# A change to a kernel

A Trainium2 kernel in raw Bass. Each change is traced through the code before it is run; then its result is given, and at the end why.

## The inputs

From the reference program:

~~~python
D_MODEL = 2048
BATCH = 1
SEQ = 256
DEPTH = 2
CHUNK = 64
N_MIXERS = 2
Q_BLOCK = 128
MLA_HEADS = 16
QK_NOPE = 128
QK_ROPE = 64
V_HEAD = 128
Q_LORA = 512
KV_LORA = 512
ROPE_THETA = 10000.0
MLA_QK = QK_NOPE + QK_ROPE
MLA_WIDTH = MLA_HEADS * V_HEAD
MLA_IN = Q_LORA + KV_LORA + QK_ROPE + MLA_WIDTH
ML_HEADS = 8
ML_QK = 128
ML_V = 256
ML_QK_WIDTH = ML_HEADS * ML_QK
ML_WIDTH = ML_HEADS * ML_V
CONV_W = 4
ML_IN = 2 * ML_QK_WIDTH + 2 * ML_WIDTH + 2 * ML_HEADS + ML_WIDTH
ALPHA = (2 * DEPTH) ** 0.25
BETA = (8 * DEPTH) ** -0.25
EPS = 1e-6
DEPTH_2 = 1
HEAD_DIM = 64
N_MIXERS_2 = 4
GROUP_WIDTH = D_MODEL // N_MIXERS_2
N_HEADS = GROUP_WIDTH // HEAD_DIM
NSA_KV_HEADS = 2
NSA_GQA = N_HEADS // NSA_KV_HEADS
CMP_LEN = 32
CMP_STRIDE = 16
SLC_LEN = 64
SLC_TOP = 16
WINDOW = 512
FORCE_BONUS = 1.0e3
N_BUCKETS = 32
MAX_DISTANCE = 1024
CONV_W_2 = 3
CHUNK_2 = 128
D_FF = -(-8 * D_MODEL // (3 * 256)) * 256
NEG_INF = -1.0e30
A_Q_COLS = N_HEADS * HEAD_DIM
def setup_inputs(seed=0):
    out = dict(first_inputs(seed))
    for name, value in second_inputs(seed + 1).items():
        if name != "x":
            out[name + "_2"] = value
    return out
def setup_inputs(seed=0):
    import zlib
    import numpy as np
    out = dict(_drawn_inputs(seed))
    spreads = {}
    factors = {'mla_q_norm': 8.0,
     'mla_kv_norm': 8.0,
     'ml_conv_b': 8.0,
     'ml_head_norm': 8.0,
     'q_gain_2': 4.564,
     'k_gain_2': 6.325}
    for name, (base, spread) in spreads.items():
        noise = np.random.default_rng([zlib.crc32(name.encode()), seed]).standard_normal(out[name].shape)
        drawn = base * np.exp(spread * noise) if base else spread * noise
        out[name] = __import__('jax').numpy.asarray(drawn.astype(out[name].dtype))
    for name, factor in factors.items():
        out[name] = (out[name] * factor).astype(out[name].dtype)
    return out
~~~

## The kernel

This version passes the check below. Parts that the changes do not touch are left out, as marked.

~~~python
import itertools
from contextlib import ExitStack
import numpy as np
import concourse.bass as bass
from concourse import mybir
F32 = mybir.dt.float32
I32 = mybir.dt.int32
FR = mybir.dt.float32r
BF = mybir.dt.bfloat16
ALU = mybir.AluOpType
ACT = mybir.ActivationFunctionType
AX = mybir.AxisListType.X
T = 256
DM = 2048
# ... lines 15 to 17 left out
HCOLS = 1024
# ... lines 19 to 23 left out
KO = 4
AHEAD = 4
UW = T + 2
def tile_order(n_blocks, nk, groups):
    order, b0 = [], 0
    for n in groups:
        order += [(b, k) for k in range(nk) for b in range(b0, b0 + n)]
        b0 += n
    return order + [(b, k) for b in range(b0, n_blocks) for k in range(nk)]
def weight_tiles():
    tiles = []
    def t_blocks(src, blocks, rows, ko=0, row0=0):
        for b, k in tile_order(len(blocks), rows // 128, ko if isinstance(ko, tuple) else (ko,)):
            tiles.append((src, row0 + k * 128, blocks[b], "w"))
    def r(a, n):
        return list(range(a, a + n))
    t_blocks("mla_w_in", [r(128 * b, 128) for b in range(8)] + [r(1024, 64) * 2], DM, KO)
    t_blocks("mla_w_in", [r(1088 + 128 * b, 128) for b in range(16)], DM)
    for g in range(4):
        t_blocks("mla_w_qb", [[192 * (4 * g + i) + 128 + 32 * half + j for i in range(4) for j in range(32)]
                              for half in range(2)], 512)
        t_blocks("mla_w_qb", [r(192 * (4 * g + i), 128) for i in range(4)], 512)
# ... lines 46 to 52 stand in the diff
    t_blocks("ml_w_in", [r(6160 + 128 * b, 128) for b in range(16)], DM)
    t_blocks("ml_w_out", [r(128 * b, 128) for b in range(16)], DM, KO)
    kv = 512
    t_blocks("w_in_2", [r(64 * i, 64) + r(64 * (4 + i), 64) for i in range(4)] +
             [r(kv + 128 * i, 128) for i in (0, 1, 2, 4)], DM, (AHEAD, 4))
    t_blocks("w_in_2", [r(kv + 128 * 3, 128) + r(kv + 128 * 5, 128) + r(1280, 24)], DM)
# ... lines 59 to 68 stand in the diff
            tiles.append(("cmp_w2_2", 0, [0], "bd"))
            tiles.append(("cmp_w2_2", 1, [0], "bd"))
    t_blocks("w_in_2", [r(c0 + 128 * b, 128) for b in range(4)], DM)
    t_blocks("w_in_2", [r(c0 + 512, 512)], DM)
    t_blocks("w_in_2", [r(b0 + 128 * b, 128) for b in range(12)], DM)
    t_blocks("w_out_2", [r(128 * b, 128) for b in range(16)], DM, KO)
    for half in range(2):
# ... lines 76 to 78 left out
        for b, k in tile_order(len(blocks), 16, (0 if half else KO,)):
            tiles.append((blocks[b][0], k * 128, blocks[b][1], "w"))
        t_blocks("w_ffn_down_2", [r(128 * b, 128) for b in range(16)], 128 * FFN_HALF, KO,
                 128 * FFN_HALF * half)
    return tiles
def tile_width(t):
    return 128 if t[3] == "bd" else len(t[2])
def pack_tiles(tiles):
    places, kinds, c = [], [tiles[0][3]], 0
    for t in tiles:
        w = tile_width(t)
        if c + w > HCOLS or t[3] != kinds[-1]:
            kinds.append(t[3])
            c = 0
        places.append((len(kinds) - 1, c))
        c += w
    if len(kinds) % 2:
        kinds.append("none")
    return places, kinds
def mix_rows():
    rows = []
    for i in range(4):
        rows += list(range(64 * i, 64 * i + 64)) + list(range(64 * (4 + i), 64 * (4 + i) + 64))
    return np.array(list(range(1024, 2048)) + list(range(512, 1024)) + rows)
PCOL = {}
_n = 0
for _name, _w in [("q_norm", 4), ("kv_norm", 4), ("ln_w", 32), ("ln_b", 32), ("conv_w", 64), ("conv_b", 16),
                  ("head_norm", 16), ("norm_mix", 16), ("norm_ffn", 16), ("q_gain", 1), ("k_gain", 1),
                  ("cmp_pos", 64), ("conv2", 12), ("group_gain", 16), ("ib", 1), ("fb", 1), ("table", 8)]:
# ... lines 108 to 123 left out
def constants():
# ... lines 125 to 150 left out
    f = (np.float64(10000.0) ** (-np.arange(0, 64, 2, dtype=np.float64) / 64)).astype(np.float32)
    put("invf", np.tile(f, 4)[:, None])
    put("rowv", (i >= 31)[:, None])
    put("ones", np.ones((128, 128)))
    put("J", np.eye(128)[::-1])
# ... lines 156 to 165 stand in the diff
    def __init__(self):
        self.tiles = weight_tiles()
        self.places, self.kinds = pack_tiles(self.tiles)
        self.n_units = len(self.kinds) // 2
        self.last_tile, self.split_no = {}, {}
        for i, (hf, _) in enumerate(self.places):
            self.last_tile[hf] = i
        for hf, kd in enumerate(self.kinds):
            if kd == "w":
                self.split_no[hf] = len(self.split_no)
        self.half_of = {s: hf for hf, s in self.split_no.items()}
        self.steps, self.now = {}, None
        self.n_tile = self.n_hi = self.loaded = 0
        self.to_load = {u: [kd != "none" for kd in self.kinds[2 * u:2 * u + 2]].count(True)
                        for u in range(self.n_units)}
        self.pe_done, self.lo_done, self.waiting = set(), set(), []
        self.of_tile, self.closes, self.close_count = [], set(), {}
        self.bank_of, self.out_count, self.half_count = {}, {}, {}
        self.outs = {"dve": 0, "act": 0}
        self.big, self.turn, self.taken = [0, 1, 2], 0, set()
        self.half_closed, self.loads_wait = {}, {}
    def section(self, name):
        self.now = self.steps.setdefault(name, [])
    def say(self, what, n=0):
        self.now.append((what, n))
# ... lines 191 to 196 left out
    def next_his(self, upto=None):
        while self.n_hi < (len(self.half_of) if upto is None else upto):
# ... lines 199 to 202 left out
            self.waiting.append((self.n_tile, s))
            self.n_hi += 1
    def los(self, age):
        while self.waiting and self.n_tile - self.waiting[0][0] >= age:
            s = self.waiting.pop(0)[1]
# ... lines 208 to 210 left out
    def tile(self, stage, n, k, what="tile"):
        i = self.n_tile
        self.n_tile += 1
        hf = self.places[i][0]
        self.los(DEFER)
        if self.kinds[hf] == "w" and self.split_no[hf] not in self.lo_done:
            self.los(0)
        self.of_tile.append((stage, n, k))
        self.say(what, i)
        if self.last_tile[hf] == i:
            self.closes.add(i)
            if self.kinds[hf] == "w":
                self.pe_done.add(self.split_no[hf])
            else:
                self.half_empty(hf)
            self.next_his()
        return i
# ... lines 228 to 232 left out
    def out(self, st, n, half=0):
        self.say(st.name + " out", 2 * n + half if st.width else n)
        if st.half:
            self.half_count[st.name, n] = len(self.half_count) + 1
        self.outs[st.by] += 1
        self.out_count[st.name, n, half] = (st.by, self.outs[st.by])
        self.taken.discard(self.bank_of[st.name, n, half])
    def proj(self, st, pre=None, by_k=False):
        due, first, ends = [], [], list(itertools.accumulate(st.groups))
        for n, k in tile_order(st.n, st.nk, st.groups):
            if k == 0:
                self.bank_of[st.name, n, 0] = st.kb[n] if n < st.ko else self.next_bank()
            i = self.tile(st, n, k)
            if k == st.nk - 1:
                self.closes.add(i)
                if n == st.ko - 1 and pre is not None:
                    pre()
                if n >= st.ko:
                    due.append(n)
                elif n + 1 in ends:
# ... lines 253 to 258 stand in the diff
                while due:
                    self.out(st, due.pop(0))
            if n + 1 in ends if by_k and n < st.ko else len(self.of_tile) % 4 == 0 if n < st.ko else k % 4 == 3:
                yield
        while first:
            self.out(st, first.pop(0))
    def proj_tm(self, st, every=4, out=True):
        for n in range(st.n):
            for half in range(2):
                self.bank_of[st.name, n, half] = self.next_bank()
            for k in range(st.nk):
                i = self.tile(st, n, k)
                if k == st.nk - 1:
                    self.closes.add(i)
                if k % every == every - 1 and k < st.nk - 1:
# ... lines 274 to 278 left out
    def pipe(self, n, stages, filler=None, pieces=0, at=(0,)):
        slots, k, done = (n + len(stages) - 1) * len(at), 0, 0
        for step in range(n + len(stages) - 1):
            for s in range(len(stages) - 1, -1, -1):
                if s in at:
# ... lines 284 to 291 left out
    def finish(self):
        assert self.n_tile == len(self.tiles)
        n, split = 0, 0
        for i in range(len(self.tiles)):
            n += i in self.closes
# ... lines 297 to 299 left out
def go(gen, n=None):
    while gen is not None and (n is None or n > 0):
        if next(gen, "end") == "end":
            return
        n = None if n is None else n - 1
def then(*gens):
    for g in gens:
        yield from g
X_PIECES = [(0, 2), (2, 2), (4, 4), (8, 4), (12, 4)]
STAGES = {}
for _s in [Stage("c", 9, 16, "dve", KO), Stage("z", 16, 16, "dve"),
# ... lines 311 to 320 stand in the diff
           Stage("ff0", 44, 16, "dve", KO), Stage("dn0", 16, 22, "dve", KO, half=False),
           Stage("ff1", 44, 16, "dve"), Stage("dn1", 16, 22, "dve", KO, half=False)]:
    STAGES[_s.name] = _s
def plan():
    p = Plan()
    say, st = p.say, STAGES
# ... lines 327 to 358 left out
    def groups():
# ... lines 360 to 366 left out
    def scores(h):
        while h // 4 not in ready:
            go(gr, 1)
        say("scores", h)
    gr = groups()
    while 0 not in ready:
        go(gr, 1)
    say("softmax table")
    wo = p.proj(st["wo0"], by_k=True)
    n_k = 0
    stages = [scores, "max", "exp", "norm", "turn", "turned", "pv", "gate"]
    for step in range(16 + len(stages) - 1):
        for s in range(len(stages) - 1, -1, -1):
# ... lines 380 to 385 left out
                    n_k += 1
            if 0 <= step - s < 16:
                if callable(stages[s]):
                    stages[s](step - s)
# ... lines 390 to 413 stand in the diff
    say("e8")
    say("conv end")
    go(p.proj(st["gates"]))
    vp = p.proj_tm(st["vm"])
    say("gate table")
# ... lines 419 to 421 left out
    say("gate sums")
# ... lines 423 to 434 left out
    say("mz end", 16)
    say("mz end", 17)
    p.section("wo1")
    p.big, p.turn = [0, 1, 2, 3, 5, 6, 7], 0
# ... lines 439 to 449 stand in the diff
    say("rs add", 2)
    go(vs, 1)
    say("rs add", 3)
    say("rs sum")
    go(vs)
# ... lines 455 to 467 stand in the diff
    say("rs")
    go(dp, 1)
    say("rs turn")
    say("p1 scale")
    say("cmp in")
    say("band out")
    go(dp, 1)
    for half in range(2):
# ... lines 476 to 488 left out
    say("cmp gelu")
    dv = p.proj_tm(st["dv"])
    go(dv, 2)
    p.tile("cmp2", 0, 0, "cmp2 tile")
    p.closes.add(p.tile("cmp2", 1, 0, "cmp2 tile"))
    say("cmp out")
    go(dv, 1)
    say("cmp norm")
# ... lines 497 to 500 left out
    def gating():
        yield from p.proj(st["u"])
        yield from p.proj_tm(st["cv"], 1)
        while next(bp, "end") != "end":
            yield
    p.pipe(8, ["d0", "d1", "d2", "d3", "d4", "d5", "d6"], gating(), 38, (0, 3, 5))
# ... lines 507 to 509 left out
    def spatial():
# ... lines 511 to 513 left out
        say("sg stats")
        go(bp, 1)
        yield
        say("sg norm")
# ... lines 518 to 530 left out
    def gn_early():
        say("gn square", 0)
# ... lines 533 to 535 left out
        say("gn square", 1)
# ... lines 537 to 544 left out
    def gn_and_out():
        say("gn square", 2)
# ... lines 547 to 555 left out
        for _ in range(8):
# ... lines 557 to 568 left out
    for half in range(2):
        p.section(f"ff{half}")
        go(p.proj(st[f"ff{half}"], None if half else lambda: say("rs ffn")))
# ... lines 572 to 576 left out
class Chain:
    def __init__(self, eng, sem):
        self.eng, self.sem, self.n = eng, sem, 0
# ... lines 580 to 583 left out
def build(nc, dr, out):
    with ExitStack() as ctx:
        def sem(name):
            return ctx.enter_context(nc.semaphore(name))
        pe, dv, ac, sp = nc.tensor, nc.vector, nc.scalar, nc.sync
        pl = plan()
        top = [nc.sbuf_base + 31 & ~31]
        def sb(name, cols, dt=F32, at=None):
            if at is None:
                at = top[0]
                top[0] += -(-4 * cols // 32) * 32
            return nc.alloc_sbuf_tensor_at(name, [128, cols], dt, offset=at)
# ... lines 596 to 608 left out
        AR = sb("AR", 21504, at=a0_)
        QKN = sb("QKN", 8192, at=xp0)
        posi = sb("posi", T, I32, at=a0_ + 4 * 19456)
        def ar(o, n):
            return AR[:, o:o + n]
        def ar_r(name, o, n):
            return sb(name, n, FR, at=a0_ + 4 * o)
        bank = [ctx.enter_context(nc.psum_tensor(f"bank{i}", [128, 512], F32)) for i in range(8)]
        def blk(t, i, n=1):
            return t[:, i * T:(i + n) * T]
# ... lines 619 to 660 left out
        def ln_parts(layer):
            SQ = LN_SQ[layer]
            return {"D": LN_D[layer], "nmu": SQ[:, 0:256], "dd": SQ[:, 256:512], "rs": SQ[:, 512:768],
                    "mrs": SQ[:, 768:1024], "A": SQ[:, 1024:2048], "B": SQ[:, 2048:3072], "S": SQ[:, 3072:3584],
                    "Q": SQ[:, 3584:4096]}
# ... lines 666 to 733 left out
        s_hi, s_lo, s_proj = sem("s_hi"), sem("s_lo"), sem("s_proj")
        s_half = sem("s_half")
# ... lines 736 to 748 left out
        s_lacc, s_ltot, s_lmu, s_lsh, s_lsq, s_lq, s_lsum, s_lvar, s_lrs = (
            sem("s_ln_" + n) for n in ("acc", "tot", "mu", "sh", "sq", "q", "sum", "var", "rs"))
# ... lines 751 to 754 left out
        s_m0, s_m1, s_m2, s_m4, s_m3, s_m5, s_m6, s_m7c, s_m7, s_m8, s_m9, s_m10 = (
            sem("s_ml_" + n) for n in ("spread", "sc", "dec", "exp", "wt", "pv", "den", "cell", "sq", "sum", "rs", "nm"))
# ... lines 757 to 761 left out
        s_g1, s_g1a, s_g2, s_g3, s_g4, s_g5z, s_g5e, s_g6, s_g7, s_g8 = (
            sem("s_st_" + n) for n in ("sc", "cp", "ln", "log", "tail", "z", "exp", "a", "pv", "out"))
        s_sgel, s_sgst, s_sgrs, s_sgn, s_sgm, s_sgo = (sem("s_sg_" + n) for n in ("gel", "st", "rs", "nm", "mm", "out"))
# ... lines 765 to 770 left out
        s_conv, s_zsl, s_raws, s_us = (sem("s_" + n) for n in ("conv", "zsl", "raws", "us"))
        def outed(name, n, half=0):
            by, count = pl.out_count[name, n, half]
# ... lines 774 to 781 left out
        for i, (st, n, k) in enumerate(pl.of_tile):
# ... lines 783 to 796 left out
        def pe_program():
# ... lines 798 to 823 left out
            def tile(i):
                st, n, k = pl.of_tile[i]
                x = operands(st.name)
                first, last = k == 0, k == st.nk - 1
                if n == st.ahead and ready(st.name, k) is not None:
                    pe.wait_ge(*ready(st.name, k))
                for half in range(2 if st.width else 1):
                    if first:
                        b = pl.bank_of[st.name, n, half]
                        take(b)
                        free[b] = outed(st.name, n, half)
                wh, wl = weights(i)
                if st.width:
                    for half in range(2):
                        o = bank[pl.bank_of[st.name, n, half]][:, 0:st.width]
                        s = slice(half * 128, (half + 1) * 128)
                        mm(o, hi_of(x, k)[:, s], wh, first, False)
                        mm(o, hi_of(x, k)[:, s], wl, False, False)
                        ins = mm(o, lo_of(x, k)[:, s], wh, False, last)
                elif n < st.ahead:
                    layer = ("conv", "p1").index(st.name)
                    if n == 0:
                        pe.wait_ge(s_ul, 17 * layer + k + 2)
                    o, h_ = bank[pl.bank_of[st.name, n, 0]][:, 0:UW], ahead_of(layer, k, 0)
                    mm(o, wh, h_, first, False)
                    mm(o, wh, ahead_of(layer, k, 1), False, False)
                    ins = mm(o, wl, h_, False, last)
                elif st.pair:
                    o = bank[pl.bank_of[st.name, n, 0]][0:wh.shape[1], :]
                    turned = last or not first and (n if n < st.ko else k) % 2
                    if turned:
                        mm(o[:, 0:T], wl, hi_of(x, k), False, False)
                    ins = mm(o, wh, blk(x, 2 * k, 2), first, last)
                    if not turned:
                        ins = mm(o[:, 0:T], wl, hi_of(x, k), False, False)
                else:
                    o = bank[pl.bank_of[st.name, n, 0]][0:wh.shape[1], 0:T]
                    mm(o, wh, hi_of(x, k), first, False)
                    mm(o, wh, lo_of(x, k), False, False)
                    ins = mm(o, wl, hi_of(x, k), False, last)
                if i in pl.closes:
                    ins.then_inc(s_proj, 1)
# ... lines 866 to 896 left out
            for what, n in pl.steps["mla"]:
# ... lines 898 to 900 left out
                elif what == "scores":
                    S = bank[3 + h % 2]
# ... lines 903 to 916 left out
                    mm(S[:, 256:384], uv[0:1, 0:128], uv[0:1, 128:256], False, True).then_inc(s_msc, 1)
# ... lines 918 to 940 left out
            def ln_sums(layer):
                W = ln_parts(layer)
# ... lines 943 to 946 left out
                mm(bank[5][:, T:2 * T], ones, W["Q"][:, 0:T], True, True).then_inc(s_lsum, 1)
# ... lines 948 to 1010 left out
            for what, n in pl.steps["p1"] + pl.steps["d"]:
# ... lines 1012 to 1020 left out
                elif what == "band out":
                    take(5)
                    pe.wait_ge(s_hot, 16)
                    mm(bank[5][0:8, 0:383], P("table", 32), hot[0:32, 0:383], True, True).then_inc(s_band, 1)
# ... lines 1025 to 1066 left out
            for what, h in pl.steps["stick"]:
                if what == "tile":
                    tile(h)
                elif what == "d0":
                    S = bank[3 + h % 2]
# ... lines 1072 to 1076 left out
                    mm(S[:, 256:384], k[:, 128:256], q[:, 128:256], True, True).then_inc(s_g1, 1)
# ... lines 1078 to 1094 left out
            for what, h in pl.steps["nsa"] + pl.steps["wo2"]:
# ... lines 1096 to 1130 left out
                elif what == "a4":
# ... lines 1132 to 1135 left out
                    for s in range(2):
                        B = bank[5 + s]
                        pe.transpose(B[:, 0:128], SY[i][:, s * 128:(s + 1) * 128], ident)
                        pe.transpose(B[:, 128:256], SX[i][:, s * 256:s * 256 + 128], ident)
                        pe.transpose(B[:, 256:384], SX[i][:, s * 256 + 128:s * 256 + 256], ident)
# ... lines 1141 to 1154 left out
            for section in ("ff0", "dn0", "ff1", "dn1"):
                for what, n in pl.steps[section]:
                    if what == "tile":
                        tile(n)
                    elif what == "rs ffn":
# ... lines 1160 to 1163 left out
        def act_program():
# ... lines 1165 to 1177 left out
            def exp_table():
                ac.preload_act_table_set("natural_log_exp_and_others")
# ... lines 1180 to 1183 left out
            for what, n in pl.steps["c"]:
# ... lines 1185 to 1200 left out
                elif what == "angles":
# ... lines 1202 to 1205 left out
                    exp_table()
# ... lines 1207 to 1228 left out
            for what, n in pl.steps["mla"]:
# ... lines 1230 to 1232 left out
                elif what[:2] in ("qr", "qn") and what[3:] == " out":
# ... lines 1234 to 1237 left out
                    to = qr[g % 2][n] if what[:2] == "qr" else blk(QKN, 2 * (4 * g + n))
                    ac.activation(to, bank[pl.bank_of[name, n, 0]][:, 0:T], ACT.Copy).then_inc(s_out["act"], 1)
# ... lines 1240 to 1246 left out
                elif what == "softmax table":
# ... lines 1248 to 1250 left out
                    exp_table()
                elif what == "exp":
                    S, m, p, s = bank[3 + h % 2], mx[h % 2], Pm[h % 4], ss[h % 2]
# ... lines 1254 to 1258 left out
                    ac.activation(p[:, 0:128], S[:, 0:128], ACT.Exp, scale=sc, bias=m[:, 0:1], accum_out=s[:, 0:1])
                    ac.activation(p[:, 128:384], S[:, 128:384], ACT.Exp, scale=sc, bias=m[:, 1:2],
# ... lines 1261 to 1269 left out
            def ln_ahead(layer, n):
                W, name = ln_parts(layer), "ln_w"
                w, b = (P("ln_w")[:, 0:16], P("ln_b")[:, 0:16]) if layer == 0 else (wn, bn)
                part = {5: (0, 4, W["A"]), 8: (4, 4, W["B"]), 11: (8, 4, W["A"]), 13: (12, 2, W["B"][:, 0:512]),
                        14: (14, 1, W["B"][:, 512:768]), 15: (15, 1, W["B"][:, 768:1024])}
# ... lines 1275 to 1280 left out
                if n in part:
                    k0, m, to = part[n]
                    ac.wait_ge(s_lsh, 6 * layer + sorted(part).index(n) + 1)
                    ac.activation(to, blk(LN_D[layer], k0, m), ACT.Square).then_inc(s_lsq, 1)
                for k in {5: (0, 1), 6: (2, 3), 8: (4,), 9: (5, 6, 7), 12: (8, 9), 13: (10, 11), 14: (12, 13),
                          15: (14, 15)}.get(n, ()):
                    ac.activation(ahead_of(layer, k, 0)[:, 0:T], blk(LN_D[layer], k), ACT.Copy,
# ... lines 1288 to 1298 stand in the diff
                if layer:
                    ac.wait_ge(*read_ahead("p1", 2 * g + 1))
                for k in (2 * g, 2 * g + 1):
                    w, b = (pcol("ln_w", k), pcol("ln_b", k)) if layer == 0 else (wn[:, k:k + 1], bn[:, k:k + 1])
                    ac.activation(hi_of(XP, k), blk(D, k), ACT.Identity, scale=w, bias=b)
                    ins = ac.activation(blk(X, k), blk(D, k), ACT.Identity, scale=pcol("ln_w", 16 * layer + k),
                                        bias=pcol("ln_b", 16 * layer + k))
                ins.then_inc(s_lxh, 1)
            def offset_part(name, n, dst):
                layer = ("conv", "p1").index(name)
# ... lines 1309 to 1311 left out
                ac.activation(dst, ln_parts(layer)["mrs"], ACT.Identity, scale=ww[n][:, 0:1],
                              bias=ww[n][:, 1:2]).then_inc(s_half, 1)
            for what, n in pl.steps["wo0"]:
                if what == "hi":
                    hi(n)
                elif what == "wo0 out":
                    ln_ahead(0, n)
            def conv_silu(n):
                ac.wait_ge(s_conv, n + 1)
                ac.activation(blk(QK, n), blk(QK, n), ACT.Silu).then_inc(s_qk, 1)
# ... lines 1322 to 1331 stand in the diff
                        conv_silu(n - 1)
            for what, n in pl.steps["gates"]:
                if what == "hi":
                    hi(n)
                elif what == "e8":
                    ac.wait_ge(*done("conv", AHEAD - 1))
                    ac.dma_start(E8, dr["late"][0:8, 766:1790]).then_inc(s_e8, 16)
                elif what == "conv end":
                    conv_silu(15)
                elif what == "gate table":
                    exp_table()
# ... lines 1343 to 1363 left out
            for what, n in pl.steps["mlstm"]:
# ... lines 1365 to 1367 left out
                elif what == "m1":
                    D = Dt[h % 2]
# ... lines 1370 to 1372 left out
                    ac.activation(D[:, 0:256], D[:, 0:256], ACT.Exp, bias=aT[:, h:h + 1])
                    ac.activation(D[:, 256:384], D[:, 256:384], ACT.Exp, bias=aT[:, 8 + h:9 + h])
# ... lines 1375 to 1414 left out
            for what, n in pl.steps["wo1"]:
                if what == "hi":
                    hi(n)
                elif what == "wo1 out":
                    ln_ahead(1, n)
            for what, n in pl.steps["p1"] + pl.steps["d"]:
                if what == "hi":
# ... lines 1422 to 1431 stand in the diff
                        ac.wait_ge(s_xsum, 1)
                    ac.activation((SQ2, SQ3, SQ4, SQ3)[n], blk(X, 4 * n, 4), ACT.Square).then_inc(s_xsq, 1)
                elif what == "rs":
                    ac.wait_ge(s_rsm, 1)
                    rstd(rsP, bank[7][:, 0:T], DM, 0).then_inc(s_rsP, 1)
                elif what == "hot in":
                    ac.wait_ge(*outed("p1", AHEAD - 1))
# ... lines 1439 to 1456 left out
                elif what == "cmp gelu":
                    ac.preload_act_table(ACT.Gelu_apprx_tanh)
                    ac.wait_ge(*done("cmp", 1))
                    ac.activation(ge[:, 0:15], bank[3][:, 0:15], ACT.Gelu_apprx_tanh)
                    ac.activation(ge[:, 16:31], bank[3][:, 16:31], ACT.Gelu_apprx_tanh).then_inc(s_ge, 1)
                    exp_table()
                elif what == "cmp out":
                    ac.wait_ge(s_kcp, 1)
                    ac.activation(sqk_, kcn_, ACT.Square).then_inc(s_qsq, 1)
                elif what == "cmp norm":
# ... lines 1467 to 1472 left out
            for what, n in pl.steps["stick"]:
# ... lines 1474 to 1480 left out
                elif what == "cv out":
                    ac.wait_ge(*done("cv", 0))
                    if n == 0:
                        ac.wait_ge(s_rsT, 1)
                    ac.activation(CV[:, n * 512:(n + 1) * 512], bank[pl.bank_of["cv", 0, n]][:, :], ACT.Copy,
                                  scale=rsT[:, n:n + 1]).then_inc(s_out["act"], 1)
                elif what == "d1":
                    S, z, e = bank[3 + h % 2], zA[h % 4], eA[h % 2]
# ... lines 1489 to 1493 left out
                    ac.activation(z, S[:, 0:384], ACT.Copy, scale=ds)
                    chain(ac.activation(e, S[:, 0:384], ACT.Abs, scale=ds))
# ... lines 1496 to 1501 left out
            for what, n in pl.steps["nsa"] + pl.steps["wo2"]:
# ... lines 1503 to 1507 left out
                elif what == "sg gelu":
# ... lines 1509 to 1511 left out
                    ac.wait_ge(*outed("cv", 0, 1))
                    ac.activation(CV, CV, ACT.Gelu_apprx_tanh).then_inc(s_sgel, 1)
                    exp_table()
                elif what == "sg stats":
# ... lines 1516 to 1519 left out
                elif what == "gn square":
# ... lines 1521 to 1561 left out
            for half in range(2):
                for what, n in pl.steps[f"ff{half}"]:
                    if what == "hi":
                        hi(n)
                    elif what == "rs ffn":
                        ac.wait_ge(s_ftot, 1)
                        rstd(rsF, bank[4][:, 0:T], DM, 0).then_inc(s_rsF, 1)
# ... lines 1569 to 1593 left out
        def dve_program():
# ... lines 1595 to 1599 left out
            def psum(name, n, half=0, width=T):
                return bank[pl.bank_of[name, n, half]][:, 0:width]
# ... lines 1602 to 1610 left out
            def whole_scaled(name, n, dst, rs):
                whole(name, n, dst)
                dv.wait_ge(*outed(name, n))
                return tt(dst, dst, rs, ALU.mult)
            def scale_halves(group, src, gains, rs, to):
                i0 = 4 * group
                for i in range(5):
                    if i < 4:
                        stt(blk(src, i), blk(src, i), gains[:, i:i + 1], rs, ALU.mult, ALU.mult).then_inc(s_nsc, 1)
                    if i > 0:
                        dv.wait_ge(s_nhi, i0 + i)
                        tt(lo_of(to, i - 1), blk(src, i - 1), hi_of(to, i - 1).bitcast(F32),
                           ALU.subtract).then_inc(s_nlo, 1)
            dv.memset(mu_acc[:, :], 0.0).then_inc(s_warm, 1)
            for what, n in pl.steps["c"]:
# ... lines 1626 to 1638 left out
                elif what == "angles":
# ... lines 1640 to 1643 left out
                    p1 = float(np.float32(6.28125))
                    p2 = float((np.float32(two_pi - 6.28125).view(np.uint32) & np.uint32(0xFFFFF000)).view(np.float32))
                    p3 = float(np.float32(two_pi - p1 - p2))
# ... lines 1647 to 1649 left out
                    for p in (p1, p2, p3):
# ... lines 1651 to 1679 left out
            for what, n in pl.steps["mla"]:
# ... lines 1681 to 1683 left out
                elif what == "rope":
                    x1, x2 = qr[n % 2]
                    A, B = qrA[n], qrB[n]
# ... lines 1687 to 1692 left out
                    chain(tt(B, x2, rt[1], ALU.add))
                    for o in (0, 64):
                        q1, q2 = slice(o, o + 32), slice(o + 32, o + 64)
                        tt(A[q2, :], x2[q1, :], rt[1][q1, :], ALU.add)
                        ins = tt(B[q1, :], x1[q2, :], rt[0][q2, :], ALU.subtract)
# ... lines 1698 to 1703 left out
                elif what == "max":
                    S, m = bank[3 + h % 2], mx[h % 2]
# ... lines 1706 to 1708 left out
                    dv.tensor_reduce(m[:, 0:1], S[:, 0:128], AX, ALU.max)
                    chain(dv.tensor_reduce(m[:, 1:2], S[:, 128:384], AX, ALU.max))
                    ts(m, m, -sc, None, ALU.mult).then_inc(s_mmx, 1)
                elif what == "norm":
# ... lines 1713 to 1732 left out
            def shift(layer, k, n):
                d = by_block(blk(LN_D[layer], k, n), n)
                tt(d, d, to_all(mu, n), ALU.add).then_inc(s_lsh, 1)
            def ln_low_ahead(layer, *blocks):
                for k in blocks:
                    dv.wait_ge(s_uh, 17 * layer + k + 2)
# ... lines 1739 to 1762 stand in the diff
                dv.wait_ge(*outed(name, n))
                if n == 3:
                    chain(tt(S, blk(D, 0, 2), blk(D, 2, 2), ALU.add))
                    tt(acc, S[:, 0:T], S[:, T:2 * T], ALU.add).then_inc(s_lacc, 1)
                    w, b = (P("ln_w")[:, 0:16], P("ln_b")[:, 0:16]) if layer == 0 else (wn, bn)
# ... lines 1768 to 1777 left out
                elif n == 6:
                    dv.wait_ge(s_lsh, i6 + 1)
                    tt(S, blk(D, 0, 2), blk(D, 2, 2), ALU.add)
                    ln_low_ahead(layer, 0, 1)
                elif n == 7:
                    dv.wait_ge(s_lsq, i6 + 1)
                    tt(Q, A[:, 0:512], A[:, 512:1024], ALU.add)
                    ln_low_ahead(layer, 2, 3)
                elif n == 8:
                    shift(layer, 4, 4)
                elif n == 9:
                    dv.wait_ge(s_lsh, i6 + 2)
                    add(S, blk(D, 4, 2))
                    add(S, blk(D, 6, 2))
                    ln_low_ahead(layer, 4, 5)
                elif n == 10:
                    dv.wait_ge(s_lsq, i6 + 2)
                    add(Q, B[:, 0:512])
                    add(Q, B[:, 512:1024])
                    ln_low_ahead(layer, 6, 7)
                elif n == 11:
                    shift(layer, 8, 4)
                elif n == 12:
                    dv.wait_ge(s_lsh, i6 + 3)
                    add(S, blk(D, 8, 2))
                    add(S, blk(D, 10, 2))
                    ln_low_ahead(layer, 8, 9)
                elif n == 13:
                    shift(layer, 12, 2)
                    dv.wait_ge(s_lsq, i6 + 3)
                    add(Q, A[:, 0:512])
                    add(Q, A[:, 512:1024])
                elif n == 14:
                    shift(layer, 14, 1)
                    ln_low_ahead(layer, 10, 11)
                elif n == 15:
                    shift(layer, 15, 1)
                    dv.wait_ge(s_lsh, i6 + 6)
# ... lines 1816 to 1822 stand in the diff
                chain(ts(W["nmu"], bank[5][:, 0:T], -1.0 / DM, None, ALU.mult))
                chain(tt(W["dd"], W["nmu"], W["nmu"], ALU.mult))
                stt(W["dd"], bank[5][:, T:2 * T], 1.0 / DM, W["dd"], ALU.mult, ALU.subtract).then_inc(s_lvar, 1)
            def ln_low(layer, g):
                dv.wait_ge(s_lxh, 8 * layer + g + 1)
                if layer == 0:
                    h_, l_ = parts(XP, 2 * g, 2)
                    tt(l_, by_block(blk(X, 2 * g, 2), 2), h_.bitcast(F32), ALU.subtract).then_inc(s_lxl, 1)
                else:
                    for k in (2 * g, 2 * g + 1):
                        ins = stt(lo_of(XP, k), blk(X, k), pcol("norm_mix", k), hi_of(XP, k).bitcast(F32),
                                  ALU.mult, ALU.subtract)
                    ins.then_inc(s_lxl, 1)
            def ln_chunk(layer, g):
                W = ln_parts(layer)
                if g == 0:
                    dv.wait_ge(s_lrs, layer + 1)
                    tt(W["mrs"], W["nmu"], W["rs"], ALU.mult).then_inc(s_lmu, 1)
                if g < 8:
                    d = by_block(blk(W["D"], 2 * g, 2), 2)
                    chain(tt(d, d, to_all(W["rs"], 2), ALU.mult))
# ... lines 1844 to 1851 stand in the diff
                chain(tt(ut, psum(name, n), rs, ALU.mult))
                tt(dst, ut, dst, ALU.add).then_inc(s_out["dve"], 1)
                dv.wait_ge(*outed(name, n))
            for what, n in pl.steps["wo0"]:
                if what == "lo":
# ... lines 1857 to 1867 stand in the diff
                    y, ps = blk(QK, n), cs[n % 2]
                    (whole_ahead if n < AHEAD else whole)("conv", n, ps)
                    if n >= AHEAD:
                        dv.wait_ge(*outed("conv", n))
# ... lines 1872 to 1878 left out
            for what, n in pl.steps["gates"]:
# ... lines 1880 to 1889 left out
                elif what == "gate sums":
# ... lines 1891 to 1906 left out
            for what, n in pl.steps["mlstm"]:
# ... lines 1908 to 1910 left out
                elif what == "m1":
                    D = Dt[h % 2]
# ... lines 1913 to 1915 left out
                    tt(D[:, 0:256], bank[3][:, 0:256], mC, ALU.add)
                    tt(D[:, 256:384], bank[3][:, 128:256], mC[:, 0:128], ALU.add).then_inc(s_m2, 1)
# ... lines 1918 to 1966 left out
            for what, n in pl.steps["wo1"]:
                if what == "lo":
                    lo(n)
                elif what == "wo1 out":
                    if n == 0:
                        tt(wn, pcol("ln_w", 16, slice(0, 128), 16), P("norm_mix"), ALU.mult).then_inc(s_wn, 1)
# ... lines 1973 to 1983 stand in the diff
                    dv.wait_ge(s_xsq, n + 1)
                    tt(SQ2, SQ2, SQ4 if n == 2 else SQ3, ALU.add).then_inc(s_xsum, 1)
                    dv.wait_ge(s_xsum, n)
                elif what == "rs sum":
                    chain(tt(SQ2[:, 0:512], SQ2[:, 0:512], SQ2[:, 512:1024], ALU.add))
                    tt(SQ2[:, 0:T], SQ2[:, 0:T], SQ2[:, T:2 * T], ALU.add).then_inc(s_xsum, 1)
                elif what == "p1 out":
                    (whole_ahead if n < AHEAD else whole)("p1", n, blk(RAW, n))
                elif what == "p1 scale":
                    dv.wait_ge(*outed("p1", 7))
# ... lines 1994 to 2007 left out
                elif what == "rs turn":
# ... lines 2009 to 2044 left out
                elif what == "cmp in":
                    for i in range(2):
                        src = blk(RAW, 4 + i)
                        win = bass.AP(src.tensor, src.offset, [list(src.ap[0]), [1, 32], [16, 15]])
# ... lines 2049 to 2067 left out
                elif what == "cmp out":
# ... lines 2069 to 2071 left out
                elif what == "cmp norm":
# ... lines 2073 to 2118 left out
            for what, n in pl.steps["nsa"] + pl.steps["wo2"]:
# ... lines 2120 to 2124 left out
                elif what == "sg stats":
# ... lines 2126 to 2130 left out
                elif what == "sg norm":
# ... lines 2132 to 2161 left out
                elif what == "a1":
# ... lines 2163 to 2165 left out
                    by = lambda ap, n: ap.rearrange("p (s k) -> p s k", s=n)
# ... lines 2167 to 2231 left out
        def sync_program():
            def load(u):
# ... lines 2234 to 2240 left out
                sp.dma_start(raw[:, o:o + 2 * HCOLS], dr["W"][u]).then_inc(s_raw[u % NRAW], 16)
# ... lines 2242 to 2245 left out
            sp.dma_start(raw[:, 0:HCOLS], dr["W"][0][:, 0:HCOLS]).then_inc(s_raw[0], 16)
            load_x(1)
            sp.dma_start(raw[:, HCOLS:2 * HCOLS], dr["W"][0][:, HCOLS:2 * HCOLS]).then_inc(s_raw0b, 16)
# ... lines 2249 to 2272 left out
def pack(inputs):
    w = {k: np.asarray(v) for k, v in inputs.items()}
    tiles = weight_tiles()
    places, kinds = pack_tiles(tiles)
    W = np.zeros((len(kinds) // 2, 128, 2 * HCOLS), np.float32)
# ... lines 2278 to 2341 left out
~~~

## The check

Each version is built for the chip and then run in the instruction-level simulator with its race detector on. The run must end, and the outputs must be finite and agree with the reference within bounds. A version can fail by a data race, a semaphore race, a deadlock, NaN or inf, wrong values, a read of memory that it has not written, or a refusal by the build. The simulator fills memory that was never written with NaN and refuses most reads of bytes that still belong to an earlier tile.

## Change 1, to the kernel above

~~~diff
--- before.py
+++ after.py
@@ -46,7 +46,7 @@
         t_blocks("mla_w_kvb", [r(256 * (4 * g + i), 128) for i in range(4)], 512)
         t_blocks("mla_w_kvb", [[256 * (4 * g + i) + 128 + j for i in range(4) for j in range(128)]], 512)
     t_blocks("mla_w_out", [r(128 * b, 128) for b in range(16)], DM, 3)
-    t_blocks("ml_w_in", [r(128 * b, 128) for b in range(16)], DM, (AHEAD, 3))
+    t_blocks("ml_w_in", [r(128 * b, 128) for b in range(16)], DM, (AHEAD, 4))
     t_blocks("ml_w_in", [r(6144, 8) * 4 + r(6152, 8)], DM)
     t_blocks("ml_w_in", [r(2048 + 512 * n, 512) for n in range(4)], DM)
     t_blocks("ml_w_in", [r(4096 + 128 * b, 128) for b in range(16)], DM)
@@ -59,10 +59,12 @@
     b0 = 1304
     c0 = b0 + 1536
     d0 = c0 + 1024
-    for b in range(8):
-        t_blocks("w_in_2", [r(d0 + 128 * b, 128)], DM)
-        for l in range(8 * b, 8 * b + 8):
-            tiles.append(("cmp_w1_2", l // 32, [l % 32], "bd"))
+    for b in range(9):
+        if b < 8:
+            t_blocks("w_in_2", [r(d0 + 128 * b, 128)], DM)
+        if b > 0:
+            for l in range(8 * b - 8, 8 * b):
+                tiles.append(("cmp_w1_2", l // 32, [l % 32], "bd"))
     for b in range(4):
         tiles += [("w_in_2", 512 * b + 128 * k, r(d0 + 1024, 512), "w") for k in range(4)]
         if b == 1:
@@ -156,10 +158,11 @@
     put("eps", np.tile([[1e-6, 1e-5, np.pi / 2, 0.0]], (128, 1)))
     return c, late
 class Stage:
-    def __init__(self, name, n, nk, by, ko=0, width=0, kb=(3, 5, 6, 7), pair=True, half=True, ahead=0):
+    def __init__(self, name, n, nk, by, ko=0, width=0, kb=(3, 5, 6, 7), pair=True, half=True, ahead=0,
+                 norm=None):
         self.name, self.n, self.nk, self.by, self.width, self.kb = name, n, nk, by, width, kb
         self.groups = ko if isinstance(ko, tuple) else (ko,)
-        self.ko, self.ahead = sum(self.groups), ahead
+        self.ko, self.ahead, self.norm = sum(self.groups), ahead, norm
         self.pair = pair and not width
         self.half = half and self.pair
 class Plan:
@@ -253,6 +256,8 @@
                     first += range(n + 1 - st.groups[ends.index(n + 1)], n + 1)
             elif n == st.ahead - 1 and k % 2:
                 self.closes.add(i)
+            if st.norm is not None and n == st.n - 1 and k == 9:
+                self.say("ln fold", st.norm)
             if first and (n >= st.ko and k % 4 == 3 or n == st.ko - 1 and n >= st.ahead > 0 and k in (12, 14)):
                 self.out(st, first.pop(0))
             if due and (due[0] < n and k == 3 or n == st.n - 1 and k == st.nk - 1):
@@ -311,10 +316,10 @@
            *(Stage(f"qr{g}", 2, 4, "act", pair=False) for g in range(4)),
            *(Stage(f"qn{g}", 4, 4, "act", pair=False) for g in range(4)),
            *(Stage(f"kn{g}", 4, 4, "dve", pair=False) for g in range(4)), *(Stage(f"v{g}", 1, 4, "act", 0, 512) for g in range(4)),
-           Stage("wo0", 16, 16, "dve", 3, 0, (0, 1, 2), half=False), Stage("conv", 16, 16, "dve", (AHEAD, 3), 0, (0, 1, 2, 4, 3, 6, 7), ahead=AHEAD),
+           Stage("wo0", 16, 16, "dve", 3, 0, (0, 1, 2), half=False, norm=0), Stage("conv", 16, 16, "dve", (AHEAD, 4), 0, (0, 1, 2, 4, 3, 5, 6, 7), ahead=AHEAD),
            Stage("gates", 1, 16, "dve", pair=False),
            Stage("vm", 4, 16, "act", 0, 512), Stage("o", 16, 16, "dve"), Stage("mz", 16, 16, "dve"),
-           Stage("wo1", 16, 16, "dve", KO, half=False), Stage("p1", 8, 16, "dve", (AHEAD, 4), 0, (0, 1, 2, 4, 3, 5, 6, 7), ahead=AHEAD),
+           Stage("wo1", 16, 16, "dve", KO, half=False, norm=1), Stage("p1", 8, 16, "dve", (AHEAD, 4), 0, (0, 1, 2, 4, 3, 5, 6, 7), ahead=AHEAD),
            Stage("vsw", 1, 16, "dve", 0, 280),
            Stage("d", 8, 16, "dve"), Stage("dv", 1, 16, "dve", 0, 512), Stage("u", 4, 16, "dve"),
            Stage("cv", 1, 16, "act", 0, 512), Stage("b", 12, 16, "dve"), Stage("wo2", 16, 16, "dve", KO, 0, (0, 1, 2, 3), half=False),
@@ -390,24 +395,24 @@
                 else:
                     say(stages[s], step - s)
     go(gr)
-    def norm(layer, g, fifths):
-        go(g, 3)
-        say("ln sums", layer)
-        say("ln stats", layer)
-        at = 3
-        for j in range(9):
-            go(g, (30 + fifths * j) // 5 - at)
-            at = (30 + fifths * j) // 5
-            say("ln chunk", j)
-            if layer and j in (4, 6, 8):
-                say("rs square", j // 2 - 2)
+    def norm(layer, g):
+        steps = {1: ["ln table"], 4: ["ln sums"], 5: ["ln stats"], 6: ["ln root", "ln low"]}
+        for at in range(29):
+            for name in steps.get(at, ()):
+                say(name, layer)
+            j = (10 * at - 80 + 22) // 23
+            if at >= 8 and (80 + 23 * j) // 10 == at:
+                say("ln chunk", j)
+                if layer and j >= 8:
+                    say("rs square", j - 8)
+            go(g, 1)
     p.section("wo0")
     p.big = [3, 6, 7]
     go(wo)
     p.section("conv")
     p.big, p.turn = [0, 1, 2, 4, 5, 3, 6, 7], 0
     cv = p.proj(st["conv"])
-    norm(0, cv, 12)
+    norm(0, cv)
     go(cv)
     p.big = [0, 1, 2]
     p.section("gates")
@@ -439,11 +444,12 @@
     go(p.proj(st["wo1"]))
     p.section("p1")
     p1 = p.proj(st["p1"])
-    norm(1, p1, 14)
+    norm(1, p1)
     go(p1)
     p.big, p.turn = [0, 1, 2, 4], 0
     vs = p.proj_tm(st["vsw"], out=False)
     say("hot in")
+    say("rs square", 2)
     say("rs add", 1)
     go(vs, 1)
     say("rs square", 3)
@@ -455,13 +461,14 @@
     p.section("d")
     def d_and_cmp():
         g = p.proj(st["d"])
-        for b in range(8):
-            for _ in range(4):
+        for b in range(9):
+            for _ in range(4 if b < 8 else 0):
                 next(g)
                 yield
-            for l in range(8 * b, 8 * b + 8):
-                i = p.tile("cmp", l // 32, l % 32, "cmp tile")
-            p.closes.add(i)
+            if b > 0:
+                for l in range(8 * b - 8, 8 * b):
+                    i = p.tile("cmp", l // 32, l % 32, "cmp tile")
+                p.closes.add(i)
         go(g)
     dp = d_and_cmp()
     go(dp, 1)
@@ -1288,11 +1295,10 @@
                                   scale=w[:, k:k + 1]).then_inc(s_uh, 1)
             def ln_root(layer):
                 W = ln_parts(layer)
-                exp_table()
                 ac.wait_ge(s_lvar, layer + 1)
                 rstd(W["rs"], W["dd"], 1, 0).then_inc(s_lrs, 1)
             def ln_chunk(layer, g):
-                if g == 8:
+                if not 0 <= g < 8:
                     return
                 D = LN_D[layer]
                 ac.wait_ge(s_lsc, 8 * layer + g + 1)
@@ -1322,10 +1328,12 @@
             for what, n in pl.steps["conv"]:
                 if what == "hi":
                     hi(n)
-                elif what == "ln stats":
+                elif what == "ln table":
+                    exp_table()
+                elif what == "ln root":
                     ln_root(0)
                 elif what == "ln chunk":
-                    ln_chunk(0, n)
+                    ln_chunk(0, n - 1)
                 elif what == "conv out":
                     (offset_part if n < AHEAD else second_half)("conv", n, cs[n % 2])
                     if n:
@@ -1422,10 +1430,12 @@
                     hi(n)
                 elif what == "p1 out":
                     (offset_part if n < AHEAD else second_half)("p1", n, blk(RAW, n))
-                elif what == "ln stats":
+                elif what == "ln table":
+                    exp_table()
+                elif what == "ln root":
                     ln_root(1)
                 elif what == "ln chunk":
-                    ln_chunk(1, n)
+                    ln_chunk(1, n - 1)
                 elif what == "rs square":
                     ac.wait_ge(s_lxh, 8 + 2 * n + 2)
                     if n == 3:
@@ -1739,24 +1749,24 @@
                     w = pcol("ln_w", k) if layer == 0 else wn[:, k:k + 1]
                     stt(ahead_of(layer, k, 1)[:, 0:T], blk(LN_D[layer], k), w,
                         ahead_of(layer, k, 0)[:, 0:T].bitcast(F32), ALU.mult, ALU.subtract).then_inc(s_ul, 1)
+            def add(to, what):
+                chain(tt(to, to, what, ALU.add))
+            def ln_fold(layer):
+                W, i6 = ln_parts(layer), 6 * layer
+                D, B, S, Q = W["D"], W["B"], W["S"], W["Q"]
+                dv.wait_ge(s_lsh, i6 + 4)
+                add(S, blk(D, 12, 2))
+                dv.wait_ge(s_lsq, i6 + 4)
+                add(Q, B[:, 0:512])
+                for t in (S, Q):
+                    add(t[:, 0:T], t[:, T:2 * T])
+                dv.wait_ge(s_lsh, i6 + 5)
+                add(S[:, 0:T], blk(D, 14))
+                dv.wait_ge(s_lsq, i6 + 5)
+                add(Q[:, 0:T], B[:, 512:768])
             def res_out(layer, n):
                 name, W, i6 = f"wo{layer}", ln_parts(layer), 6 * layer
                 D, A, B, S, Q = W["D"], W["A"], W["B"], W["S"], W["Q"]
-                def add(to, what):
-                    return chain(tt(to, to, what, ALU.add))
-                def fold(t):
-                    return tt(t[:, 0:T], t[:, 0:T], t[:, T:2 * T], ALU.add)
-                if n == 15:
-                    dv.wait_ge(s_lsh, i6 + 4)
-                    add(S, blk(D, 12, 2))
-                    chain(fold(S))
-                    dv.wait_ge(s_lsq, i6 + 4)
-                    add(Q, B[:, 0:512])
-                    chain(fold(Q))
-                    dv.wait_ge(s_lsh, i6 + 5)
-                    add(S[:, 0:T], blk(D, 14))
-                    dv.wait_ge(s_lsq, i6 + 5)
-                    add(Q[:, 0:T], B[:, 512:768])
                 dv.wait_ge(*done(name, n))
                 chain(stt(blk(D, n), blk(X, n), ALPHA, psum(name, n), ALU.mult, ALU.add))
                 tt(blk(D, n), blk(D, n), second(name, n), ALU.add).then_inc(s_out["dve"], 1)
@@ -1816,7 +1826,6 @@
                     tt(S[:, 0:T], S[:, 0:T], blk(D, 15), ALU.add).then_inc(s_lacc, 1)
                     dv.wait_ge(s_lsq, i6 + 6)
                     tt(Q[:, 0:T], Q[:, 0:T], B[:, 768:1024], ALU.add).then_inc(s_lq, 1)
-                    ln_low_ahead(layer, 12, 13, 14, 15)
             def ln_stats(layer):
                 W = ln_parts(layer)
                 dv.wait_ge(s_lsum, layer + 1)
@@ -1844,8 +1853,8 @@
                     if g == 0:
                         dv.wait_ge(s_lmu, 2 * layer + 2)
                     tt(d, d, to_all(W["mrs"], 2), ALU.add).then_inc(s_lsc, 1)
-                if g > 0:
-                    ln_low(layer, g - 1)
+                if g > 1:
+                    ln_low(layer, g - 2)
             def whole_ahead(name, n, dst):
                 rs = ln_parts(("conv", "p1").index(name))["rs"]
                 dv.wait_ge(*halved(name, n))
@@ -1857,11 +1866,15 @@
                     lo(n)
                 elif what == "wo0 out":
                     res_out(0, n)
+                elif what == "ln fold":
+                    ln_fold(0)
             for what, n in pl.steps["conv"]:
                 if what == "lo":
                     lo(n)
                 elif what == "ln stats":
                     ln_stats(0)
+                elif what == "ln low":
+                    ln_low_ahead(0, 12, 13, 14, 15)
                 elif what == "ln chunk":
                     ln_chunk(0, n)
                 elif what == "conv out":
@@ -1973,11 +1986,15 @@
                         tt(bn, pcol("ln_b", 16, slice(0, 128), 16), P("norm_mix"), ALU.mult).then_inc(s_wn, 1)
                         dv.wait_ge(s_wn, 2)
                     res_out(1, n)
+                elif what == "ln fold":
+                    ln_fold(1)
             for what, n in pl.steps["p1"] + pl.steps["d"]:
                 if what == "lo":
                     lo(n)
                 elif what == "ln stats":
                     ln_stats(1)
+                elif what == "ln low":
+                    ln_low_ahead(1, 12, 13, 14, 15)
                 elif what == "ln chunk":
                     ln_chunk(1, n)
                 elif what == "rs add":
~~~

### Trace

1. Hunks in order.
- `ml_w_in` conv tiles are regrouped from (4, 3) to (4, 4).
- In the d / `cmp_w1_2` weight order, each cmp group of 8 but the last moves one d block later.
- `Stage` gains `norm`.
- `proj` says "ln fold" at n = 15, k = 9.
- `STAGES`: conv gets groups (AHEAD, 4) and kb (0,1,2,4,3,5,6,7). wo0 and wo1 get norm 0 and 1.
- `norm()` has new timing and ten chunks. "rs square" moves to chunks 8 and 9, and square 2 to after "hot in".
- `d_and_cmp` is reordered.
- ACT: `exp_table` gets its own step, `ln_root` its own, and chunk is called with n - 1.
- DVE: `add` is hoisted, `ln_fold` is split out, `ln_low_ahead(12..15)` moves from `res_out` to "ln low", and `ln_low(g - 2)` replaces `ln_low(g - 1)`.

2. Weight order against plan order, conv. Both sides use `tile_order` with (4, 4): 64 tiles for n = 0..3, 64 for n = 4..7, then singly. AHEAD = 4, so the sides agree.

3. Weight order, d and cmp. Weights: d block 0; d 1, cmp l = 0..7; ...; d 7, l = 48..55; then b = 8: l = 56..63. Plan: `for _ in range(4 if b < 8 else 0)` draws four yields. d has ko = 0 and yields at k % 4 == 3, so that is 16 tiles, followed by `range(8 * b - 8, 8 * b)`. The orders agree, and `go(g)` only drains the generator.

4. Packing. vsw tiles are 280 wide, three to a 1024-column half, so the sixteenth leaves c = 280 and five d tiles join it. Blocks 0 and 1 leave 27 tiles: 8, 8, 8, 3, four new halves. Before, 8, 3, (bd), 8, 8 also made four. At the end bd(6) fills 8 × 128 = 1024 and `c + w > HCOLS` opens a second bd half. The half total stays the same. Could a hi be said for a half whose load needs an unsaid bd tile? The bodies of `next_his` and `half_empty` are left out; the visible part calls `half_empty` at a closing bd tile and then `next_his()`. This stays unproved, with no visible fault.

5. Is cmp read too early or its bank shared? cmp tiles now come later than before, after "cmp in". `p.big` is [0, 1, 2, 4] there, and gelu reads `bank[3]`, so d does not allocate that bank. `done("cmp", 1)` comes from the `closes` entry for l = 63. l = 0..31 completes at b = 4 before l = 32 starts at b = 5, so the two accumulation groups in bank 3 are never open together.

6. Chunk timing, by `(80 + 23 * j) // 10`: j = 0..9 gives 8, 10, 12, 14, 17, 19, 21, 24, 26, 28. Inverse check: at = 17 gives 112 // 23 = 4; at = 24 gives 182 // 23 = 7; at = 28 gives 222 // 23 = 9; at = 9 gives 1, whose step is 10, so nothing is said. Each j is said once, all within `range(29)`.

7. Chunk handshake. DVE: g = 0..7 scales and increments `s_lsc`; g = 2..9 runs `ln_low(0..7)`. ACT: n - 1 = -1 returns, 0..7 work, 8 returns by `if not 0 <= g < 8`. ACT chunk 0 (label 1) waits for `s_lsc` 1, given at DVE label 0. DVE label 2 waits for `s_lxh` 1, given at ACT label 1. Last: DVE label 9 waits for `s_lxh` 8, given at ACT label 8. No cycle, and eight increments per layer still match `8 * layer`.

8. PE against these. Yields come every four tiles and earlier tile counts are multiples of four. Tiles (4..7, k) fall in go index 16 + k. They need low chunk k // 2, said at label k // 2 + 2: k = 0 at 12 against 16; k = 8 at 21 against 24; k = 14 at 28 against 30. Every needed item is said first. For layer 1, ACT chunk g waits for `read_ahead("p1", 2 * g + 1)`: g = 0 at 10 needs index 1; g = 7 at 26 needs index 15. Both are earlier.

9. Delayed `ln_low_ahead(12..15)`: can PE deadlock on `s_ul`? "ln sums" is said after four goes, k = 0..3, needing `s_ul` 5 at most, already supplied in wo. DVE "ln stats" waits for `s_lsum`, which PE reaches. Then "ln low" at 6 supplies k = 12..15, used from index 12. DVE waits there for `s_uh`, given by ACT in `ln_ahead(15)` in the wo section. Increment order on `s_ul` is unchanged, blocks 12..15 last.

10. Does an in-place scale overwrite D before its ahead reads? Blocks 12..15 are scaled at chunks 6 and 7, while "ln low" stands at 6, before chunk 0. ACT's ahead reads of D are covered by the `s_uh` waits in `ln_low_ahead`, now still ahead of the chunks; its Square reads by `dv.wait_ge(s_lsq, i6 + 6)`. DVE's own reads come many instructions earlier, with the waits of `chain(tt(d, d, ...))` in chunks 0 to 5 between.

11. `ln_fold`. In n = 15, out(14) is said at k = 3, the fold at k = 9, out(15) at k = 15. `s_lsh` i6 + 4 and i6 + 5 come from shifts at 13 and 14. `s_lsq` i6 + 4 and i6 + 5 come from `part` 13 and 14 on ACT, said before. The Vector page of the Trainium skill warns that a same-engine read after write needs more than issue order. Here every `add` is chained, the last one too, so `res_out(15)`'s `tt(Q[:, 0:T], ...)` reads settled data. The sums are 12+13 folded, then 14, then 15: all 16 blocks once. The wo0 generator starts in the mla section, but `go(wo)` finishes it in wo0, where the handler is. Whether a left-out line still calls `fold` cannot be seen; the visible tail spells its sums out.

12. Bank 5. Conv (5, 0) at index 16 takes bank 5, whose sums DVE reads at label time 5. `kb` equals that of p1, which also runs `ln sums` on bank 5 and passes. The `take` and `free` lines inside `ln_sums` are left out, but they are one function for both layers. `ln_stats` ends its bank reads with `.then_inc(s_lvar, 1)`.

13. Conv banks after n = 7. Outs 0 and 1 come at n = 7, k = 12 and 14; then `first` = [2..7], out at k % 4 == 3: 2, 3, 4, 5 in n = 8 and 6, 7 in n = 9. `p.big` gives n = 8 bank 0, 9 bank 1, 10 bank 2, 11 bank 4, 12 bank 5, 13 bank 3. Each was released earlier. Out 0 lies in index 28, after chunk 9, so `mrs` and every low exist in DVE order.

14. Table and squares. Between "ln table" and "ln root" no printed ACT step needs another set, so `exp_table` still serves `rstd`. Squares 0 and 1 wait for `s_lxh` 10 and 12, given. Square 2 (SQ4) waits for 14 and is said before "rs add 2", which needs `s_xsq` 3. Square 3 reuses SQ3 after `s_xsum` 1 from "rs add 1", said before it. Increment order 0, 1, 2, 3 is kept. Could SQ4 clash with `hot`? Previously square 2 was written before "hot in" and read after it, so an overlap would already have broken the values.

15. Weighing. No printed line yields a failure. The riskiest new access is the late `ln_low_ahead(12..15)` read of D next to in-place scaling, closed by the "ln low" step at 6 before chunk 0 at 8. Remaining risk lies in the left-out load and lookahead code with adjacent bd halves. The forecast is a pass.

Verdict before the run: it passes the check (chance of passing: 82 in 100).

### Result

The version failed with a data race.

~~~text
RaceCondition: Single-core race (core 0)
WRITE(AR_58) without proper synchronization with prior op WRITE(AR_58) which is DVE instruction #522, but this WRITE is only synchronized with DVE instructions through #520.
Prior Instruction I-5905 : DVE TensorTensor wait:S[s_half]>=32 out=[dt.float32@AR_58_set+16640:[[21504, 128], [1, 256]]] in=[dt.float32@bank6_set:[[512, 128], [1, 256]], dt.float32@AR_58_set+16640:[[21504, 128], [1, 256]]] op=AluOpType.add  update:S[s_out_dve]++1
Current Instruction I-1894 : ACT Activation wait:S[s_proj]>=159 out=[dt.float32@AR_58_set+16640:[[21504, 128], [1, 256]]] in=[dt.float32@bank0_set+256:[[512, 128], [1, 256]], 0, 1, 0] func=ActivationFunctionType.Copy  update:S[s_half]++1
~~~

## Trying a fix

ACT instruction I-1894 copies `bank0` columns 256 on into the 256 columns of `AR_58` that DVE I-5905 (#522) filled from `bank6`; ACT is ordered only behind #520. With `kb`, bank 6 is conv block 6; block 8 takes bank 0; both use `cs[0]`. The group (AHEAD, 4) leaves `first` = [2..7] after block 7. Block 8 releases 2 to 5. At n = 9, k = 3, `first` releases 6, then `due` releases 8; 7 follows only at k = 7. Step 13 omits out 8. Reuse of `cs[0]` relies on `conv_silu(6)`, called by out 7, which now comes too late. Formerly 6 and 7 came in order. A repair can hold `due` until `first` is empty. The group stays; p1 has no ninth block, and smaller groups drain within one block.

~~~diff
--- before.py
+++ after.py
@@ -261,5 +261,5 @@
             if first and (n >= st.ko and k % 4 == 3 or n == st.ko - 1 and n >= st.ahead > 0 and k in (12, 14)):
                 self.out(st, first.pop(0))
-            if due and (due[0] < n and k == 3 or n == st.n - 1 and k == st.nk - 1):
+            if due and not first and (due[0] < n and k % 4 == 3 or n == st.n - 1 and k == st.nk - 1):
                 while due:
                     self.out(st, due.pop(0))
~~~

Conv now releases 6 at n = 9, k = 3, then 7 and 8 at k = 7, so ACT passes `conv_silu(6)` before block 8 overwrites `cs[0]`. Other stages empty `first` before `due` can act, so their order is unchanged. Block 8 holds bank 0 slightly longer, but blocks 10 to 15 can use the banks already released. The main risk is a later fault in p1 or the reordered cmp loads that this race hid. Chance of passing: 79 in 100.

The patched version passed the check.

The run confirms the out order: with `not first` in the test the race is gone and no later fault shows; the patched version was not run on a chip. It cures the fault, because `conv_silu(6)` again precedes block 8's write. Only block 8's out moves, from k = 3 to k = 7 of block 9. The change keeps every part, and no other printed stage needs mending. The change's single hunks were not tested alone.

## Why change 1 failed

The rule is that ACT's "conv out" may write `cs[n % 2]` only after DVE has finished with block n - 2. It comes from the ping-pong code. Each out after block 0's calls `conv_silu(n - 1)` after its own write, and the wait `ac.wait_ge(s_conv, n + 1)` in it protects the buffer for the next out. That holds only while outs come in block order, as they did before the change.

On a chip the values could be wrong: the architecture page of the Trainium skill says that engines run independently unless a semaphore orders them, so ACT may overwrite block 6's half before DVE adds it (not run).

The trace in hindsight. Step 13 failed. It wrote "2, 3, 4, 5 in n = 8 and 6, 7 in n = 9" and followed only `first`, as if block 8 came after them. The printed line `if due and (due[0] < n and k == 3 ...` stands right below the `first` test and fires in the same pass. The step then checked bank release and that `mrs` and the lows exist, never `cs[n % 2]` against `conv_silu(n - 1)`, which is printed in the ACT program. For the same reason the sentence of step 15, "No printed line yields a failure", is false.

The same order likely held a second fault (not run): `conv_silu(7)` waits for a count of 8, which block 8's increment can meet before block 7 is written. The DVE lines that raise `s_conv` are left out, so one count per block is inferred here. The patched version's order removes it.

Step 9 credits `ln_ahead(15)` with the `s_uh` counts of all four blocks; the printed table gives blocks 12 and 13 at n = 14, which is earlier and does no harm. The chunk timing and low-part counts of steps 6, 7 and 8 hold.

To carry over. When a change can alter the order in which a schedule emits its blocks, such as a group size where two pending lists are drained, write out the emitted block order across the hand-over and test it against every buffer indexed by block parity and every wait that counts blocks.
